# A change to a kernel

A Trainium2 kernel in raw Bass. Each change is traced through the code before it is run; then its result is given, and at the end why.

## The inputs

From the reference program:

~~~python
D_MODEL = 1024
BATCH = 1
SEQ = 128
DEPTH = 1
DEC_BATCH = 1
DEC_SEQ = 2048
PAST_LEN = 128
GRID_W = 64
MIX_W = D_MODEL
ATT_W = MIX_W // 2
RET_W = MIX_W - ATT_W
HEAD_DIM = 64
N_Q_HEADS = ATT_W // HEAD_DIM
N_KV_HEADS = 2
Q_PER_KV = N_Q_HEADS // N_KV_HEADS
KV_W = N_KV_HEADS * HEAD_DIM
N_RET_HEADS = 4
RET_DV = RET_W // N_RET_HEADS
RET_DK = RET_DV // 2
RET_QK_W = N_RET_HEADS * RET_DK
ROPE_THETA = 10000.0
Q_BLOCK = 128
RET_CHUNK = 128
N_EXPERTS = 16
EXPERT_FF = 1024
CAPACITY_FACTOR = 2
EPS = 1e-6
IN_COLS = ATT_W + 2 * KV_W + 2 * RET_QK_W + 2 * RET_W
SPLIT_POINTS = (ATT_W, ATT_W + KV_W, ATT_W + 2 * KV_W, ATT_W + 2 * KV_W + RET_QK_W,
                ATT_W + 2 * KV_W + 2 * RET_QK_W, ATT_W + 2 * KV_W + 2 * RET_QK_W + RET_W)
kernel_name = 'hymba_dit_retention_ec_step'
_drawn_inputs = setup_inputs
def setup_inputs(seed: int = 0) -> dict:
    key = jax.random.key(seed)
    ks = jax.random.split(key, 24)
    f32 = jnp.float32
    def nrm(k, shape, scale):
        return jax.random.normal(k, shape, f32) * scale
    base_decay = np.log(-np.log(1.0 - 2.0 ** (-5.0 - np.arange(N_RET_HEADS)))).astype(np.float32)
    return {
        'x_prompt': nrm(ks[0], (BATCH, SEQ, D_MODEL), 1.0),
        'x_sample': nrm(ks[1], (DEC_BATCH, DEC_SEQ, D_MODEL), 1.0),
        'cache_attn_k': nrm(ks[2], (DEC_BATCH, DEPTH, PAST_LEN, N_KV_HEADS, HEAD_DIM), 1.0),
        'cache_attn_v': nrm(ks[3], (DEC_BATCH, DEPTH, PAST_LEN, N_KV_HEADS, HEAD_DIM), 1.0),
        'state_ret': nrm(ks[4], (DEC_BATCH, DEPTH, 2, N_RET_HEADS, RET_DK, RET_DV), 0.5),
        'c': nrm(ks[5], (DEC_BATCH, D_MODEL), 1.0),
        'c_ctx': nrm(ks[6], (D_MODEL,), 1.0),
        'w_mod': nrm(ks[7], (DEPTH, D_MODEL, 6 * D_MODEL), D_MODEL ** -0.5),
        'b_mod': nrm(ks[8], (DEPTH, 6 * D_MODEL), 0.02),
        'norm1_w': 1.0 + nrm(ks[9], (DEPTH, D_MODEL), 0.02),
        'norm2_w': 1.0 + nrm(ks[10], (DEPTH, D_MODEL), 0.02),
        'w_in': nrm(ks[11], (DEPTH, D_MODEL, IN_COLS), D_MODEL ** -0.5),
        'q_norm_w': 1.0 + nrm(ks[12], (DEPTH, HEAD_DIM), 0.02),
        'k_norm_w': 1.0 + nrm(ks[13], (DEPTH, HEAD_DIM), 0.02),
        'ret_decay_logit': jnp.asarray(base_decay)[None, None, :] + nrm(ks[14], (DEPTH, 2, N_RET_HEADS), 0.1),
        'ret_gn_w': 1.0 + nrm(ks[15], (DEPTH, N_RET_HEADS, RET_DV), 0.02),
        'w_out': nrm(ks[16], (DEPTH, MIX_W, D_MODEL), MIX_W ** -0.5),
        'w_router': nrm(ks[17], (DEPTH, D_MODEL, N_EXPERTS), D_MODEL ** -0.5),
        'w_gate': nrm(ks[18], (DEPTH, N_EXPERTS, D_MODEL, EXPERT_FF), D_MODEL ** -0.5),
        'w_up': nrm(ks[19], (DEPTH, N_EXPERTS, D_MODEL, EXPERT_FF), D_MODEL ** -0.5),
        'w_down': nrm(ks[20], (DEPTH, N_EXPERTS, EXPERT_FF, D_MODEL), EXPERT_FF ** -0.5),
        'norm_f_w': 1.0 + nrm(ks[21], (D_MODEL,), 0.02),
    }
def setup_inputs(seed=0):
    import zlib
    import numpy as np
    out = dict(_drawn_inputs(seed))
    spreads = {}
    factors = {'cache_attn_k': 4.216,
     'cache_attn_v': 4.998,
     'state_ret': 3.215,
     'q_norm_w': 5.374,
     'k_norm_w': 8.168,
     'ret_gn_w': 12.875,
     'norm_f_w': 7.618,
     'norm2_w': 4.208}
    for name, (base, spread) in spreads.items():
        noise = np.random.default_rng([zlib.crc32(name.encode()), seed]).standard_normal(out[name].shape)
        drawn = base * np.exp(spread * noise) if base else spread * noise
        out[name] = __import__('jax').numpy.asarray(drawn.astype(out[name].dtype))
    for name, factor in factors.items():
        out[name] = (out[name] * factor).astype(out[name].dtype)
    return out
~~~

## The kernel

This version passes the check below. Parts that the changes do not touch are left out, as marked.

~~~python
from contextlib import ExitStack
import concourse.bass as bass
from concourse import mybir
P = 128
D = 1024
DC = D // P
T_LAT = 2048
NT = T_LAT // P
T_CTX = 128
NTA = NT + 1
GRID_W = 64
HD = 64
NQ = 8
# ... lines 14 to 26 left out
NE = 16
FF = 1024
FC = FF // P
CAP = 2 * T_LAT // NE
CAP_CTX = 2 * T_CTX // NE
SLOTS = CAP + CAP_CTX
# ... lines 33 to 42 left out
SHIFT1, SCALE1, GATE1, SHIFT2, SCALE2, GATE2 = (n * DC for n in range(6))
LAT, CTX = 0, 1
# ... lines 45 to 68 left out
    nc.tensor.matmul(out, w_hi, x_hi, start=first, stop=False)
    nc.tensor.matmul(out, w_hi, x_lo, start=False, stop=False)
    return nc.tensor.matmul(out, w_lo, x_hi, start=False, stop=last)
def conditioning_and_projection_weights(nc, g, w_hi, w_lo, a):
    with ExitStack() as ctx:
# ... lines 74 to 77 left out
        rows = k.sb("m_rows", [NV, P])
# ... lines 79 to 93 left out
        def _(sp):
            for n, (v, at) in enumerate([(a["b_mod"][0], 0), (a["norm1_w"][0], NORM1), (a["norm2_w"][0], NORM2),
                                         (a["c"][0], COND), (a["c_ctx"], COND + DC)]):
                m = v.shape[0] // P
                sp.dma_start(rows[at:at + m, :], v.rearrange("(k p) -> k p", p=P)).then_inc(rows_in, 16)
# ... lines 99 to 106 left out
        def _(pool):
            nc.gpsimd.memset(g["ident"][:, :], 0.0).then_inc(ident_in, 1)
# ... lines 109 to 112 left out
        def _(pe):
            pe.wait_ge(rows_in, 80)
            pe.wait_ge(ident_ok, 1)
            nc.tensor.transpose(ps_cols[:, :], rows[:, :], g["ident"][0:NV, 0:NV]).then_inc(cols_t, 1)
# ... lines 117 to 142 left out
        def _(dve):
# ... lines 144 to 158 left out
            nc.vector.tensor_tensor(g["mod"][:, 0:EARLY, :], ps_mod[:, :, :],
                                    cols[:, 0:EARLY].rearrange("p (e o) -> p e o", o=1).broadcast_to([P, EARLY, 2]),
                                    ALU.add).then_inc(mod_ok, 1)
            dve.wait_ge(mod_ok, 1)
            nc.vector.tensor_scalar(g["gain"][:, 0, :, :], g["mod"][:, SCALE1:SCALE1 + DC, :], 1.0, None, ALU.add).then_inc(mod_ok, 1)
            dve.wait_ge(mod_ok, 2)
            nc.vector.tensor_tensor(g["gain"][:, 0, :, :], g["gain"][:, 0, :, :],
                                    cols[:, NORM1:NORM1 + DC].rearrange("p (e o) -> p e o", o=1).broadcast_to([P, DC, 2]),
                                    ALU.mult).then_inc(mod_ok, 1)
        blocks.close()
        k.clear()
def project(nc, g, w_hi, w_lo, a, s):
    with ExitStack() as ctx:
# ... lines 172 to 178 left out
        h_hi = [k.sb(f"p_hhi{i}", [P, DC, P], F32R) for i in range(2)]
        h_lo = [k.sb(f"p_hlo{i}", [P, DC, P], F32R) for i in range(2)]
# ... lines 181 to 276 left out
        def _(pe):
# ... lines 278 to 281 left out
                    t = nc.tensor.transpose(psT[:, c, :], x[j][:, c * P:(c + 1) * P], g["ident"][:, :])
                    if c % 4 == 3:
                        t.then_inc(turned, 1)
            def groups(h, j, i, which):
                for n in which:
# ... lines 287 to 291 left out
                    for c in range(DC):
                        last = three_pass(nc, psP[n][:, 0:w], h_hi[j][:, c, :], h_lo[j][:, c, :],
                                          w_hi[:, c, at:at + w], w_lo[:, c, at:at + w], c == 0, c == DC - 1)
                    last.then_inc(mm[n], 1)
# ... lines 296 to 303 left out
        def _(act):
# ... lines 305 to 309 left out
            def modulate(h, j, i):
                who = CTX if is_ctx(i) else LAT
                act.wait_ge(hi_ok, i)
                act.wait_ge(lo_ok, i)
                for c in range(DC):
                    if c % 4 == 0:
                        act.wait_ge(turned, i * 2 + c // 4 + 1)
                    nc.scalar.activation(hT[:, c, :], psT[:, c, :], ACT.Identity, bias=g["mod"][:, SHIFT1 + c, who:who + 1],
                                         scale=g["gain"][:, 0, c, who:who + 1]).then_inc(modulated, 1)
# ... lines 319 to 321 left out
                nc.scalar.activation(h_hi[j][:, :, :], hT[:, :, :], ACT.Copy).then_inc(hi_ok, 1)
# ... lines 323 to 435 left out
def retention(nc, g, a, s):
    with ExitStack() as ctx:
# ... lines 438 to 555 left out
        def _(pool):
# ... lines 557 to 580 left out
            def gates(h, off):
# ... lines 582 to 599 left out
        def _(act):
# ... lines 601 to 604 left out
            nc.scalar.activation(cd[:, :], cdl[:, :], ACT.Exp, scale=-float(P)).then_inc(tab_a, 1)
# ... lines 606 to 756 left out
                    ins = nc.tensor.transpose(ps_a[:, c, :], qk_row[j][:, c * P:(c + 1) * P], g["ident"][:, :])
# ... lines 758 to 762 left out
                    ins = nc.tensor.transpose(ps_b[:, c, :], qfb[j][:, c, :, :].rearrange("p d f -> p (d f)"), g["ident"][:, :])
# ... lines 764 to 803 left out
                    ins = nc.tensor.transpose(ps_c[:, c, :], y[:, c * P:(c + 1) * P], g["ident"][:, :])
# ... lines 805 to 820 left out
KEY_TILES = NT + 1
# ... lines 822 to 830 left out
PIECES = [(0, 3), (3, 6), (6, 9), (9, 12), (12, 15), (15, KEY_TILES)]
GROUP = 2
NGRP = NQ // GROUP
def attention(nc, g, a, s):
    with ExitStack() as ctx:
        k = Core(nc, ctx)
        NK = NTA + 1
        scale = HD ** -0.5
# ... lines 839 to 853 left out
        sums, total_s, rsum = k.sb("a_sums", [P, 2, 3]), k.sb("a_total", [P, 2]), k.sb("a_rsum", [P, NQ])
# ... lines 855 to 857 left out
        ps_t = [k.ps(f"a_ps_t{i}", [P, 4, P]) for i in range(2)]
# ... lines 859 to 928 left out
        def mod_use(i, n):
            bank = Bank(i)
            return {e: use for h in range(NQ) for e, use in bank.step(i, h).items()}["mod", n]
# ... lines 932 to 941 left out
        def _(sp):
# ... lines 943 to 948 left out
            def load_mod(i, n):
# ... lines 950 to 953 left out
                sp.dma_start(wm[n][:, :, :], wmod_v[e] if isinstance(e, int) else
                             wmod_v[bass.ds(e, 1)].rearrange("a p k n -> (a p) k n")).then_inc(wm_in[n], 16)
            def body(i):
                if not (isinstance(i, int) and i == NT):
# ... lines 958 to 960 left out
                    src = s["q"][i + 1] if isinstance(i, int) else s["q"][bass.ds(i + 1, 1)].rearrange("a p n -> (a p) n")
# ... lines 962 to 971 left out
                if isinstance(i, int) and i == NT:
                    bank.next(), bank.next()
                    for half_at in range(2):
# ... lines 975 to 977 left out
            def store(t):
                dst = s["ct"][t] if isinstance(t, int) else s["ct"][bass.ds(t, 1)].rearrange("a p n -> (a p) n")
# ... lines 980 to 983 left out
        def _(pool):
            nc.gpsimd.memset(fold[:, :], 0.0).then_inc(fold_ok, 1)
            for half_at in range(2):
                pool.wait_ge(fold_ok, half_at + 1)
                nc.gpsimd.affine_select(out=fold[:, :], in_=fold[:, :], compare_op=ALU.not_equal, fill=1.0,
                                        base=-half_at * HD, pattern=[[-1, HD]], channel_multiplier=1).then_inc(fold_ok, 1)
        @block.tensor
        def _(pe):
            def key_tile(h, off):
# ... lines 993 to 997 left out
                for n, part in enumerate((k_hi[j], k_lo[j])):
                    for v in range(NKV):
                        ins = nc.tensor.transpose(ps_t[j][:, 2 * n + v, :],
                                                  part[:, v, :, :].bitcast(F32).rearrange("p d f -> p (d f)"),
                                                  g["ident"][:, :])
# ... lines 1003 to 1007 left out
            def turn_queries(i, half_at, bank):
# ... lines 1009 to 1012 left out
                for c in range(4):
                    ins = nc.tensor.transpose(
                        ps_t[b][:, c, :], q_parts[:, half_at * 4 + c, :, :].bitcast(F32).rearrange("p d f -> p (d f)"),
                        g["ident"][:, :])
# ... lines 1017 to 1033 left out
            def turn(i, h, n, bank):
# ... lines 1035 to 1038 left out
                for c in range(4 * n, min(4 * n + 4, KEY_TILES)):
                    ins = nc.tensor.transpose(ps_t[b][:, c % 4, :], prob[h % 2][:, c * P:(c + 1) * P], g["ident"][:, :])
                ins.then_inc(filled[b], 1)
            def value(t, grp, piece, uses_before):
# ... lines 1043 to 1048 left out
                lo, hi = PIECES[piece]
                kts = range(lo, hi) if not ctx_tile else ([KEY_TILES - 1] if piece == 0 else [])
                for c in kts:
                    src = CTX_KEYS if ctx_tile else c
                    for part in (pT_hi, pT_lo):
                        first = piece == 0 and c == kts[0] and part is pT_hi
                        last = part is pT_lo and c == KEY_TILES - 1
                        ins = nc.tensor.matmul(ps_o[:, :, :],
                                               vals[:, src, grp * GROUP // QPK, :, :].rearrange("p d f -> p (d f)"),
                                               part[grp % 2][:, c, :, :], start=first, stop=last)
                if kts and kts[-1] == KEY_TILES - 1:
                    ins.then_inc(valued, 1)
            def fold_halves(t, grp, bank):
# ... lines 1062 to 1064 left out
                for n in range(GROUP):
                    ins = nc.tensor.matmul(ps_t[b][:, 0, n * HD:(n + 1) * HD], o_sum[:, n, :], fold[:, :], start=True, stop=True)
                ins.then_inc(filled[b], 1)
            def modulation(i, n, bank):
# ... lines 1069 to 1071 left out
                for c in range(DC):
                    ins = nc.tensor.matmul(ps_t[b][:, 0, 0:2], wm[n][:, c, :], g["cc"][:, c, :],
                                           start=(c == 0), stop=(c == DC - 1))
                ins.then_inc(filled[b], 1)
            def turn_out(t, half_at, bank):
                if half_at == 0:
# ... lines 1078 to 1080 left out
                for n in range(2):
                    c = 2 * half_at + n
                    ins = nc.tensor.transpose(ps_t[b][:, n, :], att[:, 2 * c:2 * c + 2, :].rearrange("p h f -> p (h f)"),
                                              g["ident"][:, :])
                ins.then_inc(filled[b], 1)
            start = Bank(-1)
            for half_at in range(2):
                turn_queries(0, half_at, start)
# ... lines 1089 to 1091 left out
            def body(i):
                bank = Bank(i)
                for h in range(NQ):
                    uses_before = [bank.uses_of(b) for b in range(2)]
                    for kind, n in step_events(i, h):
# ... lines 1097 to 1099 left out
                        elif kind == "scores":
                            scores(*score_of(i, h), n, q_uses if h >= NQ - 2 else None)
                        elif kind == "turn":
                            turn(i, h, n, bank)
                        elif kind == "value":
                            value(*group_of(i, h), h % 2 * 3 + n, uses_before)
                        elif kind == "fold":
                            fold_halves(*fold_of(i, h), bank)
                        elif kind == "mod":
# ... lines 1109 to 1111 left out
                if isinstance(i, int) and i == NT:
# ... lines 1113 to 1116 left out
                    for half_at in range(2):
                        turn_out(i, half_at, bank)
            tiles(pe, body)
        @block.scalar
        def _(act):
            def key_tile(h, off):
# ... lines 1123 to 1130 left out
                out = keys[:, :, :, i * P:(i + 1) * P] if isinstance(i, int) else keys[:, :, :, bass.ds(i * P, P)]
                nc.scalar.activation(out.rearrange("p n v t -> p (n v) t"), ps_t[j][:, :, :], ACT.Copy).then_inc(k_kept, 1)
# ... lines 1133 to 1138 left out
            def exps(i, h, seg):
# ... lines 1140 to 1144 left out
                nc.scalar.activation(seg_probs(i, h, seg), seg_scores(seg, seg_width(i, seg)), ACT.Exp,
                                     bias=nm[:, h % 2:h % 2 + 1], scale=scale,
                                     accum_out=sums[:, h % 2, seg:seg + 1]).then_inc(exped[seg], 1)
            def leave(i, h, kind, n, b, before):
                if kind == "turn":
                    act.wait_ge(filled[b], before + 1)
                    out = pT_hi[h // 2 % 2][:, 4 * n:min(4 * n + 4, KEY_TILES), h % 2, :]
                    nc.scalar.activation(out, ps_t[b][:, 0:out.shape[1], :], ACT.Copy).then_inc(hi_kept, 1)
                elif kind == "q":
                    act.wait_ge(filled[b], before + 1)
                    nc.scalar.activation(qT[:, n * 4:n * 4 + 4, :], ps_t[b][:, :, :], ACT.Copy).then_inc(emptied[b], 1)
                elif kind == "out":
# ... lines 1157 to 1159 left out
                    nc.scalar.activation(attT[:, 2 * n:2 * n + 2, :], ps_t[b][:, 0:2, :], ACT.Copy).then_inc(emptied[b], 1)
# ... lines 1161 to 1165 left out
            for half_at in range(2):
                leave(0, 0, "q", half_at, *start.next())
            for seg in range(3):
                exps(0, 0, seg)
            def body(i):
                last_tile = isinstance(i, int) and i == NT
                bank = Bank(i)
                for h in range(NQ):
                    bank_of = bank.step(i, h)
                    for kind, n in step_events(i, h, ACT_STEP):
                        if kind == "exp":
                            exps(*exp_of(i, h), n)
                        elif kind == "keep":
# ... lines 1179 to 1183 left out
                if last_tile:
# ... lines 1185 to 1189 left out
                    for half_at in range(2):
                        leave(i + 1, 0, "out", half_at, *bank.next())
            tiles(act, body)
        @block.vector
        def _(dve):
            def key_tile(h, off):
# ... lines 1196 to 1203 left out
                out = vals[:, i, :, :, :] if isinstance(i, int) else \
                    vals[:, bass.ds(i, 1), :, :, :].rearrange("p a v d f -> p (a v) d f")
# ... lines 1206 to 1214 left out
            def maxima(i, h, seg):
# ... lines 1216 to 1219 left out
                if seg == 2:
# ... lines 1221 to 1225 left out
                    nc.vector.tensor_scalar(nm[:, h % 2:h % 2 + 1], mx[:, h % 2, 3:4], -scale, None, ALU.mult)\
                        .then_inc(nmax_ok, 1)
            def total(i, h):
                n = i * NQ + h
                dve.wait_ge(exped[2], n + 1)
                nc.vector.reduce_sum(total_s[:, h % 2:h % 2 + 1], sums[:, h % 2, segs_of(i)[0]:3], AX).then_inc(sum_ok, 1)
                dve.wait_ge(sum_ok, n + 1)
                nc.vector.reciprocal(rsum[:, h:h + 1], total_s[:, h % 2:h % 2 + 1]).then_inc(rsum_ok, 1)
            def leave(i, h, kind, n, b, before):
                if kind == "turn":
# ... lines 1236 to 1238 left out
                    nc.vector.tensor_tensor(pT_lo[h // 2 % 2][:, out, h % 2, :], ps_t[b][:, 0:m, :],
                                            pT_hi[h // 2 % 2][:, out, h % 2, :].bitcast(F32), ALU.subtract)\
                        .then_inc(emptied[b], 1)
                elif kind == "fold":
                    combine(*fold_of(i, h), b, before)
            def keep_modulation(i, n, b, before):
                e = EARLY + 2 * i + n
                dve.wait_ge(filled[b], before + 1)
                if isinstance(e, int):
                    out, bias = g["mod"][:, e, :], g["cols"][:, e:e + 1]
                else:
                    out = g["mod"][:, bass.ds(e, 1), :].rearrange("p a w -> p (a w)")
                    bias = g["cols"][:, bass.ds(e, 1)]
                nc.vector.tensor_tensor(out, ps_t[b][:, 0, 0:2], bias.broadcast_to([P, 2]), ALU.add).then_inc(emptied[b], 1)
            def second_gain():
# ... lines 1254 to 1256 left out
                nc.vector.tensor_scalar(g["gain"][:, 1, :, :], g["mod"][:, SCALE2:SCALE2 + DC, :], 1.0, None, ALU.add)\
                    .then_inc(gain_ok, 1)
                dve.wait_ge(gain_ok, 1)
                nc.vector.tensor_tensor(g["gain"][:, 1, :, :], g["gain"][:, 1, :, :],
                                        g["cols"][:, NORM2:NORM2 + DC].rearrange("p (e o) -> p e o", o=1)
                                        .broadcast_to([P, DC, 2]), ALU.mult).then_inc(gain_ok, 1)
            def combine(t, grp, b, before):
                dve.wait_ge(filled[b], before + 1)
                nc.vector.tensor_tensor(att[:, GROUP * grp:GROUP * (grp + 1), :],
                                        ps_t[b][:, 0, :].rearrange("p (h f) -> p h f", f=HD),
                                        spread(rsum[:, GROUP * grp:GROUP * (grp + 1)], [P, GROUP, HD]), ALU.mult)\
                    .then_inc(emptied[b], 1)
            def body(i):
                last_tile = isinstance(i, int) and i == NT
                bank = Bank(i)
                for h in range(NQ):
# ... lines 1273 to 1275 left out
                    for kind, n in step_events(i, h, DVE_STEP):
                        if kind == "scores":
                            maxima(*score_of(i, h), n)
                        elif kind == "total":
                            total(i, h)
                        elif kind == "mod":
# ... lines 1282 to 1295 left out
def output_projection(nc, g, a, s):
    with ExitStack() as ctx:
# ... lines 1298 to 1315 left out
        ps_t = k.ps("o_ps_t", [P, DC, P])
# ... lines 1317 to 1375 left out
        def _(pe):
            for who in range(2):
                pe.wait_ge(gate_ok, who)
                for c in range(DC):
                    ins = nc.tensor.matmul(ps_w[1][:, c // 4, (c % 4) * P:(c % 4 + 1) * P],
                                           g["mod"][:, GATE1 + c, who:who + 1].broadcast_to([P, P]), g["ident"][:, :],
# ... lines 1382 to 1384 left out
            def mix(h, off, n):
                i, j = 2 * h + off, off % 2
                if n == 0:
# ... lines 1388 to 1391 left out
                    elif exists(h, off - 2):
# ... lines 1393 to 1402 left out
            def turn(h, off):
# ... lines 1404 to 1407 left out
                for c in range(DC):
                    t = nc.tensor.transpose(ps_t[:, c, :], xn[j][:, c * P:(c + 1) * P], g["ident"][:, :])
# ... lines 1410 to 1430 left out
        def _(act):
# ... lines 1432 to 1441 left out
            def exps(h, off):
# ... lines 1443 to 1446 left out
                nc.scalar.activation(ex[:, :], ps_r[:, :], ACT.Exp, bias=nm[:, :], accum_out=es[:, :]).then_inc(ex_ok, 1)
            def body(h, off):
                i, j = 2 * h + off, off % 2
                who = CTX if known(h, off, NT) else LAT
# ... lines 1451 to 1461 left out
                for c in range(DC):
                    if c % 4 == 0:
                        act.wait_ge(turned, i * 2 + c // 4 + 1)
                    nc.scalar.activation(hT[:, c, :], ps_t[:, c, :], ACT.Identity, bias=g["mod"][:, SHIFT2 + c, who:who + 1],
                                         scale=g["gain"][:, 1, c, who:who + 1]).then_inc(modulated, 1)
# ... lines 1467 to 1469 left out
        def _(dve):
            for who in range(2):
                dve.wait_ge(gate_mm, who + 1)
                nc.vector.tensor_copy(gate1[:, who, :], ps_w[1][:, :, :].rearrange("p a b -> p (a b)")).then_inc(gate_ok, 1)
# ... lines 1474 to 1491 left out
            def affinities(h, off):
# ... lines 1493 to 1496 left out
                to = g["aff"][:, i, :] if isinstance(i, int) else g["aff"][:, bass.ds(i, 1), :].rearrange("p a e -> p (a e)")
                nc.vector.tensor_scalar(to, ex[:, :], er[:, :], None, ALU.mult).then_inc(aff_ok, 1)
            def body(h, off):
                i, j = 2 * h + off, off % 2
                who = CTX if known(h, off, NT) else LAT
# ... lines 1502 to 1505 left out
                nc.vector.tensor_tensor(x1[j][:, :], ps_w[j][:, :, :].rearrange("p a b -> p (a b)"), gate1[:, who, :], ALU.mult)\
# ... lines 1507 to 1527 left out
def selection(nc, g, a, s):
    with ExitStack() as ctx:
# ... lines 1530 to 1550 left out
        iota_i, iota_b = k.sb("s_iota_i", [P, CAP], I32), k.sb("s_iota_b", [P, CAP], BF16)
# ... lines 1552 to 1557 left out
        hot = [k.sb(f"s_hot{i}", [P, NT, CAP], BF16) for i in range(2)]
# ... lines 1559 to 1578 left out
        def _(pool):
# ... lines 1580 to 1586 left out
            nc.gpsimd.iota(iota_i[:, :], [[1, CAP]], base=0, channel_multiplier=0).then_inc(made, 1)
# ... lines 1588 to 1590 left out
        def _(pe):
            for n in range(2):
                nc.tensor.transpose(ps_pos[:, n * P:(n + 1) * P],
                                    aff[:, n * TR:(n + 1) * TR, :].rearrange("p t e -> p (t e)"), g["ident"][:, :])
            nc.tensor.transpose(ps_pos[0:NE, 2 * P:3 * P], aff[:, NT, :], g["ident"][:, :]).then_inc(turned, 1)
# ... lines 1596 to 1604 left out
            for n in range(2):
                ins = nc.tensor.transpose(ps_pos[:, n * P:(n + 1) * P],
                                          cand[:, n:n + 1].bitcast(F32).broadcast_to([P, P]), g["ident"][:, :])
# ... lines 1608 to 1610 left out
            for n, src in enumerate((eq, sel)):
# ... lines 1612 to 1621 left out
            def lists(h, off):
# ... lines 1623 to 1626 left out
                def vals(t):
                    if isinstance(e, int):
                        return val[:, t, e, :]
                    return val[:, t, bass.ds(e, 1), :].rearrange("p a n -> p (a n)")
                for half_at in range(CAP // P):
                    for t in range(NT):
                        nc.tensor.matmul(ps_got[j][half_at][:, :], hot[j][:, t, half_at * P:(half_at + 1) * P], vals(t),
# ... lines 1634 to 1637 left out
        def _(dve):
# ... lines 1639 to 1643 left out
            nc.vector.memset(less_cap[:, 0:1], -float(CAP)).then_inc(up, 1)
            nc.vector.memset(less_cap[:, 1:2], -float(CAP_CTX)).then_inc(up, 1)
            nc.vector.memset(cap[:, 0:NE], float(CAP)).then_inc(up, 1)
# ... lines 1647 to 1661 left out
            def search(r):
# ... lines 1663 to 1666 left out
                nc.vector.tensor_tensor(cand_up[:, :], cand[:, :], bits_i[:, bass.ds(r + 1, 1)].broadcast_to([P, 2]),
                                        ALU.bitwise_xor).then_inc(cand_up_ok, 1)
                dve.wait_ge(counted, r + 1)
                nc.vector.tensor_scalar(drop[:, :], ps_cnt[:, 0:2], 0.0, bits_f[:, bass.ds(r, 1)], ALU.is_lt, ALU.mult)\
# ... lines 1671 to 1681 left out
            for lo, hi, at in ((0, NT, 0), (NT, NTA, NE)):
                nc.vector.tensor_tensor(gt[:, lo:hi, :], aff[:, lo:hi, :], per_tile(tf[:, at:at + NE], hi - lo), ALU.is_gt)\
                    .then_inc(fin, 1)
                nc.vector.tensor_tensor(eq[:, lo:hi, :], aff[:, lo:hi, :], per_tile(tf[:, at:at + NE], hi - lo), ALU.is_equal)\
# ... lines 1686 to 1693 left out
            for lo, hi, at in ((0, NT, 0), (NT, NTA, NE)):
                link(nc.vector.tensor_tensor(sel[:, lo:hi, :], ps_pos[:, lo * NE:hi * NE].rearrange("p (t e) -> p t e", e=NE),
                                             per_tile(need[:, at:at + NE], hi - lo), ALU.is_le))
# ... lines 1697 to 1715 left out
            def keep(h, off):
                e = 2 * h + off
                dve.wait_ge(hot_mm, e + 1)
                for n in range(3):
                    m = P if n < 2 else CAP_CTX
                    to = got[0:m, e, n, :] if isinstance(e, int) else \
                        got[0:m, bass.ds(e, 1), n, :].rearrange("p a v -> p (a v)")
                    nc.vector.tensor_copy(to, ps_got[off % 2][n][0:m, :]).then_inc(got_ok, 1)
            def marks(h, off):
# ... lines 1725 to 1727 left out
                for t in range(NTA):
                    at = slot[:, t, e:e + 1] if isinstance(e, int) else slot[:, t, bass.ds(e, 1)]
# ... lines 1730 to 1739 left out
            link(nc.vector.tensor_tensor(g["gates"][:, :, :], got[:, :, :, 2], got[:, :, :, 3], ALU.add))
            link(nc.vector.tensor_tensor(g["gates"][:, :, :], g["gates"][:, :, :], got[:, :, :, 4], ALU.add))
        blocks.close()
        k.clear()
def experts(nc, g, a, s):
    with ExitStack() as ctx:
        k = Core(nc, ctx)
        BC = 256
        RING = 4
        PER = 3 * FF // BC
        AHEAD = 3
        ROWS = [P, P, CAP_CTX]
        raw = [k.sb(f"e_raw{i}", [P, DC, BC]) for i in range(RING)]
        w_hi = [k.sb(f"e_w_hi{i}", [P, DC, BC], F32R) for i in range(RING)]
        w_lo = [k.sb(f"e_w_lo{i}", [P, DC, BC], F32R) for i in range(RING)]
        xg = k.sb("e_xg", [P, 3, D])
        xT = k.sb("e_xT", [P, DC, SLOTS])
        x_hi, x_lo = k.sb("e_x_hi", [P, DC, SLOTS], F32R), k.sb("e_x_lo", [P, DC, SLOTS], F32R)
        act_g = [k.sb(f"e_act{i}", [P, SLOTS]) for i in range(2)]
        hT = k.sb("e_hT", [P, 2, SLOTS])
        h_hi, h_lo = k.sb("e_h_hi", [P, FC, SLOTS], F32R), k.sb("e_h_lo", [P, FC, SLOTS], F32R)
        yT = k.sb("e_yT", [P, DC, SLOTS])
        yg = k.sb("e_yg", [P, 3, D])
        BANKS = 6
        ps = [k.ps(f"e_ps{i}", [P, 512]) for i in range(BANKS)]
        ps_t = [k.ps(f"e_ps_t{i}", [P, 512]) for i in range(2)]
        w_in, w_hi_ok, w_lo_ok, used = k.sems("e_w_in", RING), k.sem("e_w_hi_ok"), k.sem("e_w_lo_ok"), k.sem("e_used")
        x_turned, xT_ok, x_hi_ok, x_lo_ok = (k.sem(f"e_{n}") for n in ("x_turned", "xT_ok", "x_hi_ok", "x_lo_ok"))
        xg_in, y_out = g["xg_in"], g["y_out"]
        mm_done, silu_ok, prod_ok, h_hi_ok, h_lo_ok = (k.sem(f"e_{n}") for n in ("mm_done", "silu_ok", "prod_ok", "h_hi_ok", "h_lo_ok"))
        yT_ok, y_turned, yg_ok = (k.sem(f"e_{n}") for n in ("yT_ok", "y_turned", "yg_ok"))
        blocks = ctx.enter_context(ExitStack())
# ... lines 1772 to 1777 stand in the diff
                body(e, False)
            body(NE - 1, True)
        def weights(n, e):
            w = (a["w_gate"], a["w_up"])[n % 2] if n < 8 else a["w_down"]
            b = n // 2 if n < 8 else n - 8
            w = w[0, e] if isinstance(e, int) else w[0, bass.ds(e, 1)].rearrange("a k n -> (a k) n")
            return w.rearrange("(c p) n -> p c n", p=P)[:, :, b * BC:(b + 1) * BC]
        @block.sync
        def _(sp):
            def body(e, last):
                for n in range(PER):
                    if n >= RING:
                        sp.wait_ge(w_lo_ok, e * PER + n - RING + 1)
                    else:
                        sp.wait_ge(w_lo_ok, e * PER + n - RING + 1)
                    sp.dma_start(raw[n % RING][:, :, :], weights(n, e)).then_inc(w_in[n % RING], 16)
            for n in range(PER):
                if n >= RING:
                    sp.wait_ge(w_lo_ok, n - RING + 1)
                sp.dma_start(raw[n % RING][:, :, :], weights(n, 0)).then_inc(w_in[n % RING], 16)
            with sp.Fori(1, NE) as e:
                body(e, False)
        @block.gpsimd
        def _(pool):
            xn_rows = s["xn"].rearrange("t p d -> (t p) d")
            x1_rows = s["x1"].rearrange("t p d -> (t p) d")
            def gather(e):
                if e:
                    pool.wait_ge(x_turned, e * DC)
                for n, m in enumerate(ROWS):
                    pool.indirect_dma_start(xg[0:m, n, :], None, xn_rows,
                                            bass.IndirectOffsetOnAxis(ap=g["token"][0:m, e, n:n + 1], axis=0)).then_inc(xg_in, 16)
            gather(0)
            for e in range(NE):
                if e + 1 < NE:
                    gather(e + 1)
                pool.wait_ge(yg_ok, (e + 1) * 6)
                if e:
                    pool.wait_ge(y_out, e * 48)
                for n, m in enumerate(ROWS):
                    pool.indirect_dma_start(x1_rows, bass.IndirectOffsetOnAxis(ap=g["token"][0:m, e, n:n + 1], axis=0),
                                            yg[0:m, n, :], None, compute_op=ALU.add).then_inc(y_out, 16)
# ... lines 1820 to 1838 stand in the diff
                for half_at in range(2):
# ... lines 1840 to 1845 stand in the diff
                    ins.then_inc(mm_done, 1)
            def free_bank(e, q):
                q -= BANKS
                if q < 0:
                    return
                if q < 2 * FC:
                    pe.wait_ge(prod_ok, e * FC + (q // 4) * 2 + q % 2 + 1)
                else:
                    pe.wait_ge(yT_ok, e * 2 * DC + (q - 2 * FC + 1) * 2)
# ... lines 1855 to 1881 stand in the diff
                act.wait_ge(w_in[n % RING], (e * (PER // RING) + n // RING + 1) * 16)
# ... lines 1883 to 1906 stand in the diff
                            act.wait_ge(mm_done, e * NP + q + 1)
                            act.wait_ge(prod_ok, e * FC + n if isinstance(n, int) else 0)
                            nc.scalar.activation(act_g[half_at][:, :], ps[q % BANKS][:, 0:SLOTS], ACT.Silu).then_inc(silu_ok, 1)
                    elif n < 8:
                        act.wait_ge(prod_ok, e * FC + n + 1)
                        nc.scalar.activation(h_hi[:, n - 1:n + 1, :], hT[:, :, :], ACT.Copy).then_inc(h_hi_ok, 1)
                    else:
                        for half_at in range(2):
                            q = 2 * n + half_at
                            c = q - 2 * FC
                            act.wait_ge(mm_done, e * NP + q + 1)
                            if c == 0:
                                act.wait_ge(y_turned, e * 6)
# ... lines 1920 to 1927 stand in the diff
            def split(e, n):
                dve.wait_ge(w_hi_ok, e * PER + n + 1)
                nc.vector.tensor_tensor(w_lo[n % RING][:, :, :], raw[n % RING][:, :, :], w_hi[n % RING][:, :, :].bitcast(F32),
                                        ALU.subtract).then_inc(w_lo_ok, 1)
            def rows(e):
                dve.wait_ge(x_hi_ok, e + 1)
                nc.vector.tensor_tensor(x_lo[:, :, :], xT[:, :, :], x_hi[:, :, :].bitcast(F32), ALU.subtract).then_inc(x_lo_ok, 1)
# ... lines 1935 to 1944 stand in the diff
                            q = 2 * n + half_at
                            dve.wait_ge(mm_done, e * NP + q + 1)
                            dve.wait_ge(silu_ok, e * FC + n + half_at)
                            nc.vector.tensor_tensor(hT[:, half_at, :], act_g[half_at][:, :], ps[q % BANKS][:, 0:SLOTS], ALU.mult)\
                                .then_inc(prod_ok, 1)
# ... lines 1950 to 1967 stand in the diff
    with ExitStack() as ctx:
        k = Core(nc, ctx)
        B = 4
        x = [k.sb(f"f_x{i}", [P, D]) for i in range(B)]
        y = [k.sb(f"f_y{i}", [P, D]) for i in range(B)]
        junk = k.sb("f_junk", [P, D], BF16)
        w = k.sb("f_w", [P, D])
        half = k.sb("f_half", [P, 1])
        ss, ms, rs = (k.sb(f"f_{n}", [P, B]) for n in ("ss", "ms", "rs"))
        w_in, x_in, y_out, half_ok = k.sem("f_w_in"), k.sems("f_x_in", B), k.sems("f_y_out", B), k.sem("f_half_ok")
        sq_ok, ms_ok, rs_ok, y_ok = (k.sem(f"f_{n}") for n in ("sq_ok", "ms_ok", "rs_ok", "y_ok"))
        block = ctx.enter_context(nc.Block())
        @block.sync
        def _(sp):
            sp.dma_start(w[:, :], a["norm_f_w"].rearrange("(o d) -> o d", o=1).broadcast_to([P, D])).then_inc(w_in, 16)
            for i in range(NTA):
                if i >= B:
                    sp.wait_ge(y_ok, i - B + 1)
                sp.dma_start(x[i % B][:, :], s["x1"][i]).then_inc(x_in[i % B], 16)
        @block.gpsimd
        def _(pool):
            nc.gpsimd.memset(half[:, :], -0.5).then_inc(half_ok, 1)
            pool.wait_ge(half_ok, 1)
            for i in range(NTA):
                b = slice(i % B, i % B + 1)
# ... lines 1993 to 1995 left out
        def _(act):
            def store(i):
                act.wait_ge(y_ok, i + 1)
                dst = a["y_prompt"][0] if i == NT else a["y_sample"][0, i * P:(i + 1) * P, :]
                act.dma_start(dst, y[i % B][:, :]).then_inc(y_out[i % B], 16)
# ... lines 2001 to 2007 left out
            for b in range(B):
                act.wait_ge(y_out[b], 16 * ((NTA + B - 1 - b) // B))
        @block.vector
        def _(dve):
            dve.wait_ge(w_in, 16)
            for i in range(NTA):
# ... lines 2014 to 2017 left out
                if i >= B:
                    dve.wait_ge(y_out[i % B], 16 * (i // B))
                nc.vector.scalar_tensor_tensor(out=y[i % B][:, :], in0=x[i % B][:, :], scalar=rs[:, b], in1=w[:, :],
                                               op0=ALU.mult, op1=ALU.mult).then_inc(y_ok, 1)
def build(nc, a):
# ... lines 2023 to 2028 left out
    with ExitStack() as ctx:
        k = Core(nc, ctx)
        g = {"ident": k.sb("ident", [P, P]), "mod": k.sb("mod", [P, 6 * DC, 2]),
             "cols": k.sb("cols", [P, NV]), "cc": k.sb("cc", [P, DC, 2]),
             "gain": k.sb("gain", [P, 2, DC, 2]), "aff": k.sb("aff", [P, NTA, NE]),
             "token": k.sb("token", [P, NE, 3], I32), "gates": k.sb("gates", [P, NE, 3]),
             "xg_in": k.sem("e_xg_in"), "y_out": k.sem("e_y_out")}
# ... lines 2036 to 2078 left out
~~~

## The check

Each version is built for the chip and then run in the instruction-level simulator with its race detector on. The run must end, and the outputs must be finite and agree with the reference within bounds. A version can fail by a data race, a semaphore race, a deadlock, NaN or inf, wrong values, a read of memory that it has not written, or a refusal by the build. The simulator fills memory that was never written with NaN and refuses most reads of bytes that still belong to an earlier tile. The race detector takes semaphore waits and drains, with what follows from them, as order. Queue order serves between TensorE's matmuls and transposes, except in the row-tile case below; on another engine it does not order a compute instruction's write after an earlier compute instruction's read, whatever the distance. It also counts as data races, when nothing orders them, two engines on one PSUM bank and 32-partition quadrant, reads included; two matmuls from different row tiles of one tiling mode into one bank and quadrant; and two Pool instructions in which different Q7 cores both read or both write the same 16 partitions, the cores being counted from each operand's start partition. A wait on an engine's compute instruction covers its earlier compute instructions. Most reads of SBUF or PSUM bytes last written under another tensor's name are refused, padding included.

## Change 1, to the kernel above

~~~diff
--- before.py
+++ after.py
@@ -1772,6 +1772,8 @@
         block = blocks.enter_context(nc.Block())
         NP = 3 * FF // P
         assert NP % BANKS == 0 and PER % RING == 0
+        SUMS_AFTER = {0: (0, 1), 1: (2, 3), 2: (4, 5)}
+        ROWS_AFTER = {3: (0, 1), 4: (2, 3), 5: (4, 5), 7: (6, 7)}
         def over_experts(eng, body):
             body(0, False)
             with eng.Fori(1, NE - 1) as e:
@@ -1820,19 +1822,32 @@
             pool.wait_ge(y_out, NE * 48)
         @block.tensor
         def _(pe):
-            def turn_rows(e):
-                pe.wait_ge(xg_in, (e + 1) * 48)
-                for c in range(DC):
-                    b = c % 2
-                    if c >= 2:
-                        pe.wait_ge(xT_ok, e * 2 * DC + (c - 1) * 2)
-                    elif not (isinstance(e, int) and e == 0):
-                        pe.wait_ge(xT_ok, e * 2 * DC)
-                        pe.wait_ge(yg_ok, (e - 1) * 6)
-                    for n, m in enumerate(ROWS):
-                        ins = nc.tensor.transpose(ps_t[b][:, n * P:n * P + m], xg[0:m, n, c * P:(c + 1) * P],
-                                                  g["ident"][0:m, 0:m])
-                    ins.then_inc(x_turned, 1)
+            def turn_rows(e, c):
+                b = c % 2
+                if c == 0:
+                    pe.wait_ge(xg_in, (e + 1) * 48)
+                if c >= 2:
+                    pe.wait_ge(xT_ok, e * 2 * DC + (c - 1) * 2)
+                elif not (isinstance(e, int) and e <= 1):
+                    pe.wait_ge(yg_ok, (e - 1) * 6)
+                elif e == 1:
+                    pe.wait_ge(xT_ok, 2 * DC)
+                for n, m in enumerate(ROWS):
+                    ins = nc.tensor.transpose(ps_t[b][:, n * P:n * P + m], xg[0:m, n, c * P:(c + 1) * P],
+                                              g["ident"][0:m, 0:m])
+                ins.then_inc(x_turned, 1)
+            def turn_sums(e, q):
+                n, half_at = q // 2, q % 2
+                m = ROWS[n]
+                if q == 0:
+                    pe.wait_ge(yT_ok, (e + 1) * 2 * DC)
+                    pe.wait_ge(xT_ok, (min(e + 2, NE) if isinstance(e, int) else e + 2) * 2 * DC)
+                if q >= 2:
+                    pe.wait_ge(yg_ok, e * 6 + q - 1)
+                for c in range(4):
+                    ins = nc.tensor.transpose(ps_t[q % 2][0:m, c * P:(c + 1) * P], yT[:, half_at * 4 + c, n * P:n * P + m],
+                                              g["ident"][:, :])
+                ins.then_inc(y_turned, 1)
             def load_products(e, n, x_h, x_l):
                 pe.wait_ge(w_hi_ok, e * PER + n + 1)
                 pe.wait_ge(w_lo_ok, e * PER + n + 1)
@@ -1840,6 +1855,9 @@
                     q = 2 * n + half_at
                     free_bank(e, q)
                     for c in range(DC):
+                        if q == 2 * FC and c in (0, DC - 2):
+                            pe.wait_ge(h_hi_ok, e * 4 + 3 + c // (DC - 2))
+                            pe.wait_ge(h_lo_ok, e * 4 + 3 + c // (DC - 2))
                         r = slice(half_at * P, (half_at + 1) * P)
                         ins = three_pass(nc, ps[q % BANKS][:, 0:SLOTS], w_hi[n % RING][:, c, r], w_lo[n % RING][:, c, r],
                                          x_h[:, c, :], x_l[:, c, :], c == 0, c == DC - 1)
@@ -1855,27 +1873,19 @@
             def body(e, last):
                 pe.wait_ge(x_hi_ok, e + 1)
                 pe.wait_ge(x_lo_ok, e + 1)
-                for n in range(8):
-                    load_products(e, n, x_hi, x_lo)
-                if not last:
-                    turn_rows(e + 1)
-                pe.wait_ge(h_hi_ok, (e + 1) * 4)
-                pe.wait_ge(h_lo_ok, (e + 1) * 4)
-                for n in range(8, PER):
-                    load_products(e, n, h_hi, h_lo)
-                pe.wait_ge(yT_ok, (e + 1) * 2 * DC)
-                for q in range(6):
-                    n, half_at = q // 2, q % 2
-                    m = ROWS[n]
-                    if q < 2:
-                        pe.wait_ge(xT_ok, (e + 2) * 2 * DC if not last else (e + 1) * 2 * DC)
-                    pe.wait_ge(yg_ok, e * 6 + max(q - 1, 0))
-                    for c in range(4):
-                        ins = nc.tensor.transpose(ps_t[q % 2][0:m, c * P:(c + 1) * P], yT[:, half_at * 4 + c, n * P:n * P + m],
-                                                  g["ident"][:, :])
-                    ins.then_inc(y_turned, 1)
-            turn_rows(0)
+                for n in range(PER):
+                    load_products(e, n, *((x_hi, x_lo) if n < 8 else (h_hi, h_lo)))
+                    if not (isinstance(e, int) and e == 0):
+                        for q in SUMS_AFTER.get(n, ()):
+                            turn_sums(e - 1, q)
+                    if not last:
+                        for c in ROWS_AFTER.get(n, ()):
+                            turn_rows(e + 1, c)
+            for c in range(DC):
+                turn_rows(0, c)
             over_experts(pe, body)
+            for q in range(6):
+                turn_sums(NE - 1, q)
         @block.scalar
         def _(act):
             def split(e, n):
@@ -1883,24 +1893,33 @@
                 if not (isinstance(e, int) and e == 0 and n < RING):
                     act.wait_ge(mm_done, (e * PER + n - RING + 1) * 2)
                 nc.scalar.activation(w_hi[n % RING][:, :, :], raw[n % RING][:, :, :], ACT.Copy).then_inc(w_hi_ok, 1)
-            def rows(e):
+            def rows(e, c):
+                if c == 0 and not (isinstance(e, int) and e == 0):
+                    act.wait_ge(x_lo_ok, e)
+                act.wait_ge(x_turned, e * DC + c + 1)
+                for lo, hi, who in ((0, CAP, LAT), (CAP, SLOTS, CTX)):
+                    nc.scalar.activation(xT[:, c, lo:hi], ps_t[c % 2][:, lo:hi], ACT.Identity,
+                                         bias=g["mod"][:, SHIFT2 + c, who:who + 1],
+                                         scale=g["gain"][:, 1, c, who:who + 1]).then_inc(xT_ok, 1)
+            def rows_hi(e):
+                act.wait_ge(xT_ok, (e + 1) * 2 * DC)
                 if not (isinstance(e, int) and e == 0):
-                    act.wait_ge(x_lo_ok, e)
-                for c in range(DC):
-                    act.wait_ge(x_turned, e * DC + c + 1)
-                    for lo, hi, who in ((0, CAP, LAT), (CAP, SLOTS, CTX)):
-                        nc.scalar.activation(xT[:, c, lo:hi], ps_t[c % 2][:, lo:hi], ACT.Identity,
-                                             bias=g["mod"][:, SHIFT2 + c, who:who + 1],
-                                             scale=g["gain"][:, 1, c, who:who + 1]).then_inc(xT_ok, 1)
-                act.wait_ge(xT_ok, (e + 1) * 2 * DC)
+                    act.wait_ge(mm_done, (e - 1) * NP + 2 * FC)
                 nc.scalar.activation(x_hi[:, :, :], xT[:, :, :], ACT.Copy).then_inc(x_hi_ok, 1)
             for n in range(AHEAD):
                 split(0, n)
-            rows(0)
+            for c in range(DC):
+                rows(0, c)
+            rows_hi(0)
             def body(e, last):
                 for n in range(PER):
                     if not (last and n + AHEAD >= PER):
                         split(e, n + AHEAD)
+                    if not last:
+                        for c in ROWS_AFTER.get(n - 1, ()):
+                            rows(e + 1, c)
+                        if n == 8:
+                            rows_hi(e + 1)
                     if n < 8 and n % 2 == 0:
                         for half_at in range(2):
                             q = 2 * n + half_at
@@ -1920,8 +1939,6 @@
                             for lo, hi, who in ((0, CAP, LAT), (CAP, SLOTS, CTX)):
                                 nc.scalar.activation(yT[:, c, lo:hi], ps[q % BANKS][:, lo:hi], ACT.Copy,
                                                      scale=g["mod"][:, GATE2 + c, who:who + 1]).then_inc(yT_ok, 1)
-                    if n == 7 and not last:
-                        rows(e + 1)
             over_experts(act, body)
         @block.vector
         def _(dve):
@@ -1935,10 +1952,23 @@
             for n in range(AHEAD):
                 split(0, n)
             rows(0)
+            def sums(e, q):
+                n, half_at = q // 2, q % 2
+                m = ROWS[n]
+                if q == 0 and not (isinstance(e, int) and e == 0):
+                    dve.wait_ge(y_out, e * 48)
+                dve.wait_ge(y_turned, e * 6 + q + 1)
+                gate = g["gates"][0:m, e, n:n + 1] if isinstance(e, int) else \
+                    g["gates"][0:m, bass.ds(e, 1), n:n + 1].rearrange("p a n -> p (a n)")
+                nc.vector.tensor_scalar(yg[0:m, n, half_at * 512:(half_at + 1) * 512], ps_t[q % 2][0:m, :], gate, None, ALU.mult)\
+                    .then_inc(yg_ok, 1)
             def body(e, last):
                 for n in range(PER):
                     if not (last and n + AHEAD >= PER):
                         split(e, n + AHEAD)
+                    if not (isinstance(e, int) and e == 0):
+                        for q in SUMS_AFTER.get(n - 1, ()):
+                            sums(e - 1, q)
                     if n < 8 and n % 2:
                         dve.wait_ge(h_lo_ok, e * 4 + n // 2)
                         for half_at in range(2):
@@ -1950,18 +1980,11 @@
                         dve.wait_ge(h_hi_ok, e * 4 + n // 2 + 1)
                         nc.vector.tensor_tensor(h_lo[:, n - 1:n + 1, :], hT[:, :, :], h_hi[:, n - 1:n + 1, :].bitcast(F32),
                                                 ALU.subtract).then_inc(h_lo_ok, 1)
-                    if n == 7 and not last:
+                    if n == 8 and not last:
                         rows(e + 1)
-                dve.wait_ge(y_out, e * 48)
-                for q in range(6):
-                    n, half_at = q // 2, q % 2
-                    m = ROWS[n]
-                    dve.wait_ge(y_turned, e * 6 + q + 1)
-                    gate = g["gates"][0:m, e, n:n + 1] if isinstance(e, int) else \
-                        g["gates"][0:m, bass.ds(e, 1), n:n + 1].rearrange("p a n -> p (a n)")
-                    nc.vector.tensor_scalar(yg[0:m, n, half_at * 512:(half_at + 1) * 512], ps_t[q % 2][0:m, :], gate, None, ALU.mult)\
-                        .then_inc(yg_ok, 1)
             over_experts(dve, body)
+            for q in range(6):
+                sums(NE - 1, q)
         blocks.close()
         k.clear()
 def final_norm(nc, g, a, s):
~~~

### Trace

1. The diff, hunk by hunk.
- Header: adds `SUMS_AFTER` and `ROWS_AFTER`, Python tables only.
- PE: `turn_rows(e, c)` becomes one column chunk; `turn_sums(e, q)` is new. They touch `ps_t[0..1]`, `xg`, `yT`, `x_turned`, `y_turned`, and wait on `xT_ok`, `yg_ok`, `yT_ok`, `xg_in`.
- `load_products`: waits on `h_hi_ok` and `h_lo_ok` move inside q = 16.
- PE `body`: one loop over n = 0..11. The closing block, with `pe.wait_ge(yT_ok, (e + 1) * 2 * DC)`, goes; the sums of e-1 now follow products n = 0, 1, 2 of e.
- ACT: `rows(e, c)` and `rows_hi(e)`, spread over n = 4, 5, 6, 8; the `n == 7` call goes.
- DVE: `sums(e, q)` at n = 1, 2, 3 of the next expert; `rows(e + 1)` moves to n = 8; a tail is added.

2. Constants: PER = 12, NP = 24, BANKS = 6, FC = DC = 8, RING = 4, AHEAD = 3. Products q = 0..23 use `ps[q % 6]`.

3. Could `turn_sums` overwrite `ps_t` too early? For e' = 0 (during body 1) q = 0 waits `xT_ok` >= 32, meaning rows(0) and rows(1) have been read out. For e' = 14 it is min(16, 16)\*16 = 256; for e' = 15 also 256, the final total. q = 2 waits `yg_ok` >= e'\*6 + 1, the sum q = 0 in the same bank. These waits cover both banks.

4. Could `turn_rows` do so? In body 0, E = 1, c = 0, 1 wait `xT_ok` >= 16, so rows(0) is complete. In body 5, E = 6 waits `yg_ok` >= 30, five experts' sums, which are 0..4, including e-1 = 4. c = 2 waits E\*16 + 2, the two reads of c = 0. A symbolic E is at least 2, so it takes the `yg_ok` branch rightly. Closed.

5. Is there a cycle? In body e, PE after n = 3 waits for `yg_ok` e\*6 and `xg_in` (e+2)\*48. DVE makes the first at n = 3, after split(e, 6), which needs ACT split(e, 6), which waits `mm_done` (e\*12+3)\*2, products 0..2. Pool needs the same `yg_ok` count for scatter e-1, then issues gather(e+1) on `x_turned` (e+1)\*8, met in body e-1. ACT at n = 4 awaits `x_turned` after split(e, 7), which needs no product past 3. At n = 8 ACT awaits product 7 and rows 6, 7, which PE issues after n = 7. PE at q = 16 needs `h_hi_ok` e\*4+3, then +4 at c = 6; ACT gives the fourth at n = 7, before its n = 8 waits. No cycle appears.

6. Are `x_hi` and `x_lo` overwritten while product 7 reads them? `rows_hi(E)` waits `mm_done` (E-1)\*24 + 16, all sixteen gate and up products. DVE's `x_lo` write waits `x_hi_ok`, which follows. `xT` reuse waits `x_lo_ok` E. The `yT` reuse at c = 0 waits `y_turned` e\*6, all of e-1's sums. `yg` reuse waits `y_out` e\*48. All ordered.

7. Are `h_hi` and `h_lo` of e-1 safe from body e's writes? ACT at n = 1 waits `prod_ok` e\*8 + 2, which follows `mm_done` for q = 2, 3 of e. Matmuls complete in program order, as the Trainium skill's TensorE page states, so the down products of e-1 are finished.

8. Now the product banks across the expert boundary. `free_bank` has `q -= BANKS` and `if q < 0: return`, so q = 0..5 of expert e carry no wait of their own. Their banks 0..5 last held q = 18..23 of e-1, that is c = 2..7, read by ACT into `yT`. The removed closing block held `yT_ok` (e+1)\*16 before the next body, which covered this. The new wait of that value sits in `turn_sums(e - 1, 0)`, called after `load_products(e, 0, ...)`. So q = 2..5 (n = 1, 2) are covered, while q = 0 and 1 come before it.

9. Does another wait cover q = 0, 1? Take e = 1. Before product 0, PE waits `x_hi_ok` 2, `x_lo_ok` 2, `w_hi_ok` 13 and `w_lo_ok` 13.
- `x_hi_ok` 2 comes from ACT body 0, n = 8, before that step's yT reads.
- `w_hi_ok` 13 is split(0, 12), issued at ACT n = 9 as `split(e, n + AHEAD)`, the first statement of that step. The reads of q = 18, 19 (`ps[0]`, `ps[1]`, c = 2, 3) come later in the same step. A wait on it covers only earlier ACT instructions, up to q = 16, 17.
- `w_lo_ok` 13 is DVE's, resting on `w_hi_ok` 13; `x_lo_ok` rests on `x_hi_ok`. DVE takes nothing from yT there.

10. Could an earlier PE wait reach further? The last `free_bank` waits of expert 0 are q = 22 and 23: `yT_ok` 0\*16 + 2 and + 4, for q = 16 and 17. The `turn_rows(1, ...)` waits concern `xT_ok`, whose last needed entry precedes n = 8's yT. None reaches `yT_ok` 6 or 8, the counts for q = 18, 19. In body 0 itself the banks are fresh; from body 1 on, every boundary has this gap.

11. So matmul q = 0 of expert 1 writes `ps[0]` over all 128 partitions while ACT's reads of q = 18 from `ps[0]` are unordered with it; likewise `ps[1]` and q = 19. The products of n = 10 and 11 stand between in time, so the values may well survive, but time is not order. The Trainium skill's PSUM page asks for a semaphore guard by bank and quadrant between engines.

12. Weighing: turns, sums, gathers, splits and ring reuse are all closed, and no hang or illegal operand was found. The unguarded write of `ps[0]` and `ps[1]` at the expert boundary lacks an ordering edge on every schedule. The forecast is a data race between TensorE and ScalarE, first met at the start of expert 1.

Verdict before the run: it fails with a data race (chance of passing: 5 in 100).

### Result

The version failed with a data race.

~~~text
PsumBankConflict: PSUM bank conflict (core 0): PE WRITE(e_ps0) and the earlier Activation READ(e_ps0) both use PSUM bank 0, partitions 0-31, and nothing orders them: the earlier instruction is Activation instruction #1851 and engine PE is only synchronized with Activation instructions through #1849.
Prior Instruction I-13320 : ACT Activation out=[dt.float32@e_yT_set+800:[[2176, 128], [1, 16]]] in=[dt.float32@e_ps0_set+256:[[512, 128], [1, 16]], 0, dt.float32@mod_set+85:[[96, 128], [1, 1]], 0] func=ActivationFunctionType.Copy  update:S[e_yT_ok]++1
Current Instruction I-11731 :  PE Matmult wait:S[e_w_lo_ok]>=R[PE_tmp_11727] out=[dt.float32@e_ps0_set:[[512, 128], [1, 272]]] in=[dt.float32r@e_x_hi_set:[[2176, 128], [1, 272]], dt.float32r@e_w_hi0_set:[[2048, 128], [1, 128]]] start_tensor_calc=True stop_tensor_calc=False tile_size=(128, 128) tile_position=(0, 0) 
~~~

## Trying a fix

Step 9 found this fault. PE I-11731 overwrites `ps[0]` (`e_ps0`) for q = 0 of expert 1. ACT I-13320 reads it into `e_yT_set+800`, that is c = 2, columns 256 to 271, so q = 18. PE knows Activation only through #1849; the read is #1851. `free_bank` must wait at the boundary.

~~~diff
--- before.py
+++ after.py
@@ -1866,4 +1866,6 @@
                 q -= BANKS
                 if q < 0:
+                    if not (isinstance(e, int) and e == 0):
+                        pe.wait_ge(yT_ok, e * 2 * DC + (q + 1) * 2)
                     return
                 if q < 2 * FC:
~~~

After the subtraction q is -6 to -1, so the waits are `yT_ok` at e*16 - 10 up to e*16: both reads of q = 18 to 23 of the previous expert, each before its bank is overwritten. Those reads need only products already issued and `y_turned` (e-1)*6, met in the previous body, so no cycle arises. Waits for q = 2 to 5 repeat a stronger one. The remaining risk is a hidden fault in the moved transposes, whose printed counts close on recount. Chance of passing: 90 in 100.

The patched version passed the check.

The run confirms that the wait in `free_bank` removes the conflict and that no second fault shows in the simulator; the patched version was not run on a chip. It cures the fault and gives up only overlap of q = 0 and 1 with the `yT` copies they wait for. One phrase is too narrow: "need only products already issued". Those copies also follow `split(e, n + AHEAD)` in ACT's order, which waits on `w_in`. No other place to mend shows.

## Why change 1 failed

The deciding rule is the check's: two engines on one PSUM bank and 32-partition quadrant need order, reads included. Before the change, the closing block's `pe.wait_ge(yT_ok, (e + 1) * 2 * DC)` supplied it for the products that `free_bank` lets through.

On a chip, the Trainium skill's PSUM page makes an overlap a `PSUM_COLLISION` with wrong reads. Whether ACT could lag that far was not run, so harm is possible but unproven.

The trace in hindsight. The forecast was right. Steps 8 to 10 decided it, and they hold: q = 0 and 1 run before `turn_sums(e - 1, 0)`, and no earlier wait of PE reaches `yT_ok` 6 or 8. Step 3 is incomplete for e' = 15. There the last reads of `ps_t` are DVE's `sums(14, 4)` and `sums(14, 5)` in body 15, which `xT_ok` 256 does not cover. The wait on `yT_ok` 256 does, because ACT waits for `prod_ok` 128 at n = 7, before its last `yT` copies, and DVE makes that count after those sums.

The patched version's pass settles, for the simulator, the doubts closed in steps 3 to 7 about `ps_t`, cycles, `x_hi`, `yT`, `yg` and `h_hi`. The partner case, `ps[1]` with q = 19, lies in the same gap and was not reported; the patched wait for q = 1, which comes to e\*16 - 8, covers it.

To carry over. When a closing block is moved into the next loop trip, list the buffers its waits released implicitly, and check the first uses in that trip that run before the moved wait, especially where a ring's own guard returns early for its first round.
